# A change to a kernel

A Trainium2 kernel in raw Bass. Each change is traced through the code before it is run; then its result is given, and at the end why.

## The inputs

From the reference program:

~~~python
D_MODEL = 1024
BATCH = 1
SEQ = 256
DEPTH = 1
EPS = 1e-6
GDN_HEADS = 4
GDN_DK = 128
GDN_DV = 128
CONV_K = 4
CHUNK = 64
SWA_HEADS = 8
SWA_DH = 64
DILATED_BRANCHES = ((128, 1), (512, 4), (2048, 16))
SWA_BLOCK = 128
REL_BUCKETS = 32
REL_MAX_DIST = 2048
N_EXPERTS = 32
TOP_K = 4
D_FF = D_MODEL
SWIGLU_LIMIT = 7.0
SWIGLU_ALPHA = 1.702
MOE_BLOCK = 256
IN_WIDTHS = (GDN_HEADS * GDN_DK, GDN_HEADS * GDN_DK, GDN_HEADS * GDN_DV, GDN_HEADS * GDN_DV,
             GDN_HEADS, GDN_HEADS, SWA_HEADS * SWA_DH, SWA_HEADS * SWA_DH, SWA_HEADS * SWA_DH)
IN_DIM = sum(IN_WIDTHS)
CONV_DIM = 2 * GDN_HEADS * GDN_DK + GDN_HEADS * GDN_DV
MIX_WIDTH = GDN_HEADS * GDN_DV + SWA_HEADS * SWA_DH
kernel_name = 'hymba_gdn_dilated_swa_moe'
_drawn_inputs = setup_inputs
def setup_inputs(seed: int = 0) -> dict:
    key = jax.random.key(seed)
    ks = jax.random.split(key, 18)
    f32 = jnp.float32
    L = DEPTH
    nrm = jax.random.normal
    dt = jnp.exp(jax.random.uniform(ks[5], (L, GDN_HEADS), f32, math.log(1e-3), math.log(1e-1)))
    return {
        'x': nrm(ks[0], (BATCH, SEQ, D_MODEL), f32),
        'norm1_w': 1.0 + 0.05 * nrm(ks[1], (L, D_MODEL), f32),
        'w_in': nrm(ks[2], (L, D_MODEL, IN_DIM), f32) * D_MODEL ** -0.5,
        'conv_w': nrm(ks[3], (L, CONV_K, CONV_DIM), f32) * CONV_K ** -0.5,
        'a_log': jnp.log(jax.random.uniform(ks[4], (L, GDN_HEADS), f32, 1.0, 16.0)),
        'dt_bias': dt + jnp.log(-jnp.expm1(-dt)),
        'gdn_norm_w': 1.0 + 0.05 * nrm(ks[6], (L, GDN_DV), f32),
        'q_norm_w': 1.0 + 0.05 * nrm(ks[7], (L, SWA_DH), f32),
        'k_norm_w': 1.0 + 0.05 * nrm(ks[8], (L, SWA_DH), f32),
        'rel_bias': 0.5 * nrm(ks[9], (REL_BUCKETS, SWA_HEADS), f32),
        'w_out': nrm(ks[10], (L, MIX_WIDTH, D_MODEL), f32) * MIX_WIDTH ** -0.5,
        'norm2_w': 1.0 + 0.05 * nrm(ks[11], (L, D_MODEL), f32),
        'w_router': nrm(ks[12], (L, D_MODEL, N_EXPERTS), f32) * D_MODEL ** -0.5,
        'b_router': 0.01 * nrm(ks[13], (L, N_EXPERTS), f32),
        'w_gate_up': nrm(ks[14], (L, N_EXPERTS, D_MODEL, 2 * D_FF), f32) * D_MODEL ** -0.5,
        'b_gate_up': 0.01 * nrm(ks[15], (L, N_EXPERTS, 2 * D_FF), f32),
        'w_down': nrm(ks[16], (L, N_EXPERTS, D_FF, D_MODEL), f32) * D_FF ** -0.5,
        'b_down': 0.01 * nrm(ks[17], (L, N_EXPERTS, D_MODEL), f32),
    }
def setup_inputs(seed=0):
    import zlib
    import numpy as np
    out = dict(_drawn_inputs(seed))
    spreads = {}
    factors = {'k_norm_w': 4.171, 'b_gate_up': 8.0, 'b_down': 8.0}
    for name, (base, spread) in spreads.items():
        noise = np.random.default_rng([zlib.crc32(name.encode()), seed]).standard_normal(out[name].shape)
        drawn = base * np.exp(spread * noise) if base else spread * noise
        out[name] = __import__('jax').numpy.asarray(drawn.astype(out[name].dtype))
    for name, factor in factors.items():
        out[name] = (out[name] * factor).astype(out[name].dtype)
    return out
~~~

## The kernel

This version passes the check below. Parts that the changes do not touch are left out, as marked.

~~~python
import math
from contextlib import ExitStack
import concourse.bass as bass
import numpy as np
from concourse import mybir
ALU = mybir.AluOpType
ACT = mybir.ActivationFunctionType
AX_X = mybir.AxisListType.X
F32 = mybir.dt.float32
I32 = mybir.dt.int32
U32 = mybir.dt.uint32
P = 128
EPS = 1e-6
HG, DK = 4, 128
# ... lines 15 to 18 left out
N_EXP, TOP_K = 32, 4
LIMIT, ALPHA = 7.0, 1.702
FINE_BLOCKS = 10
LATE_BLOCKS, LAST_ORDER = 20, 24
TABLE_BLOCK = 12
SLOTS = 64
# ... lines 25 to 66 left out
GDN_SEQ = [(t, s) for kind, t, s in ORDER if kind == "gdn"]
# ... lines 68 to 71 left out
class Tally:
    def __init__(self, eng, sem):
        self.eng, self.sem, self.n = eng, sem, 0
    def mark(self, ins):
        ins.then_inc(self.sem, 1)
        self.n += 1
    def step(self, ins):
        self.mark(ins)
        self.eng.wait_ge(self.sem, self.n)
def hybrid_layer(nc, x, norm1_w, w_in, conv_w, a_log, dt_bias, gdn_norm_w, q_norm_w, k_norm_w,
                 rel_bias, w_out, norm2_w, w_router, b_router, w_gate_up, b_gate_up, w_down,
                 b_down, dist_table, out):
    S, D = x.shape[1], x.shape[2]
    T = S // P
    KT = D // P
# ... lines 87 to 89 left out
    MAXB = N_EXP + (S * TOP_K - N_EXP) // SLOTS + 1
# ... lines 91 to 93 left out
    with ExitStack() as ctx:
        def sb(name, shape, dt=F32):
            return ctx.enter_context(nc.sbuf_tensor(name, shape, dt))
        def sem(name):
            return ctx.enter_context(nc.semaphore(name))
        SLOT = 2048
# ... lines 100 to 112 left out
        qkT = sb("qkT", [P, 2, HS // 2, S])
# ... lines 114 to 121 left out
        ones = sb("ones", [P, P])
        ucum = sb("ucum", [P, P])
        ustr = sb("ustr", [P, P])
        m_in, m_out, m_tri = (gate[:, 1, P * i:P * (i + 1)] for i in range(3))
        iota_p = sb("iota_p", [P, P])
# ... lines 127 to 134 left out
        rows_sel = sb("rows_sel", [P, P])
        nrows = rows_sel[0:2 * KT, :]
        w12 = sb("w12", [P, 2 * KT])
        w2p = sb("w2p", [P, KT])
        nrm = sb("nrm", [P, 8, 32])
# ... lines 140 to 142 left out
        win_at = sb("win_at", [1, MAXB], I32)
# ... lines 144 to 153 left out
        MAT = [dict(N=mats[:, 3 * t + 0], L=mats[:, 3 * t + 1], A=mats[:, 3 * t + 2],
                    D=zpm[:, 3 * t + 0], E=zpm[:, 3 * t + 1], F=zpm[:, 3 * t + 2],
# ... lines 156 to 158 left out
        fdist = pt[0:HS, 0, 0:TW]
        dtab = pt[0:REL_BUCKETS + 1, 1, 0:TW]
        wout = store[:, REST + 4 * SLOT:REST + 8 * SLOT].rearrange("p (k n) -> p k n", n=D)
# ... lines 162 to 175 stand in the diff
        GB = qk[:, 2, 256 + T * MAXB:256 + 2 * T * MAXB].rearrange("p (t b) -> p t b", t=T)
        r3 = qk[:, 3]
        tables = store[0:N_EXP, REST - 1024:REST - 512]
        top = [r3[:, 16 * t:16 * t + 8] for t in range(T)]
# ... lines 180 to 184 left out
        rm = [RM[:, t, 0:N_EXP] for t in range(T)]
        gates = [GB[:, t, 0:N_EXP] for t in range(T)]
        share = [r3[:, 320 + 32 * t:352 + 32 * t] for t in range(T)]
# ... lines 188 to 191 left out
        more, end, beg, cnt, extra_at = (col[0:N_EXP, c:c + 1] for c in (24, 25, 26, 27, 28))
        minus_one = col[0:N_EXP, 3:4]
        within, beyond = (tables[:, 192 + P * i:192 + P * (i + 1)] for i in range(2))
        win_of, jump = r3[:, 448:480], r3[:, 480:512]
        at = [left[t][:, 0:N_EXP] for t in range(T)]
        pos4 = nrm[:, 7, 8:16]
        bank = [ctx.enter_context(nc.psum_tensor(f"bank{i}", [P, 512], F32)) for i in range(8)]
        swa_s = [bank[5], bank[6]]
        fd_dram = nc.dram_tensor("bias_by_distance", [HS, P, TW], F32, kind="Internal").ap()
        ld_x = [sem(f"ld_x{t}") for t in range(T)]
        ld_nrows, ld_w2p, ld_ba, ld_small, ld_rel = (
            sem(n) for n in ("ld_nrows", "ld_w2p", "ld_ba", "ld_small", "ld_rel"))
        ld_win = [sem(f"ld_win{i}") for i in range(4)]
        ld_first = sem("ld_first")
# ... lines 206 to 212 stand in the diff
        w12_psum, w12_ready, wr_ready = sem("w12_psum"), sem("w12_ready"), sem("wr_ready")
        x_sq, diag_ready, xT_psum, xnT_ready = sem("x_sq"), sem("diag_ready"), sem("xT_psum"), sem("xnT_ready")
        dist_psum, dist_ready, cw_ready = (sem(n) for n in ("dist_psum", "dist_ready", "cw_ready"))
        z_psum, z_evac, ba_psum = sem("z_psum"), sem("z_evac"), sem("ba_psum")
        ba_fold = sem("ba_fold")
        dec_dve, dec_act, g_ready, ug_ready = sem("dec_dve"), sem("dec_act"), sem("g_ready"), sem("ug_ready")
        gc_psum, gcrow_psum, gap_ready, e_ready = (
            sem(n) for n in ("gc_psum", "gcrow_psum", "gap_ready", "e_ready"))
        swa_sq, swa_ss, swa_root, swa_normed = sem("swa_sq"), sem("swa_ss"), sem("swa_root"), sem("swa_normed")
        qkT_psum = sem("qkT_psum")
        conv_ready, silu_ready, gsilu = sem("conv_ready"), sem("silu_ready"), sem("gsilu")
        l2_sq, l2_psum, l2_root, l2_done = sem("l2_sq"), sem("l2_psum"), sem("l2_root"), sem("l2_done")
        gdn_psum, gdn_dve, gdn_act = sem("gdn_psum"), sem("gdn_dve"), sem("gdn_act")
        s_psum, s_max, p_exp, p_ready, pt_psum, pt_ready, o_psum, o_ready = (
            sem(n) for n in ("s_psum", "s_max", "p_exp", "p_ready", "pt_psum", "pt_ready", "o_psum", "o_ready"))
        h_psum, h_ready, h_sq, h_rstd, hn_ready, hT_psum, hT_left, hT_right = (
            sem(n) for n in ("h_psum", "h_ready", "h_sq", "h_rstd", "hn_ready", "hT_psum", "hT_left", "hT_right"))
        lg_psum, lg_max, lg_exp, mask_ready, gates_ready, gT_psum, gT_ready = (
            sem(n) for n in ("lg_psum", "lg_max", "lg_exp", "mask_ready", "gates_ready", "gT_psum", "gT_ready"))
        cnt_psum, nb_ready, end_psum, rank_psum, rt_psum, rt_ready, tab_psum, tab_ready = (
            sem(n) for n in ("cnt_psum", "nb_ready", "end_psum", "rank_psum", "rt_psum", "rt_ready", "tab_psum",
                             "tab_ready"))
        w_used = sem("w_used")
        wgu_used, wdn_used = sem("wgu_used"), sem("wdn_used")
        g_min, sig_ready, act_ready, actT_psum, actT_ready = (
            sem(n) for n in ("g_min", "sig_ready", "act_ready", "actT_psum", "actT_ready"))
# ... lines 239 to 244 stand in the diff
            sem(n) for n in ("counts_ready", "off_psum", "win_ready", "pad_ready", "chosen_ready", "ch_psum",
                             "held", "xs_ready"))
        up_step, out_left, out_right, st_right = (sem(n) for n in ("up_step", "out_left", "out_right", "st_right"))
        block = ctx.enter_context(nc.Block())
# ... lines 249 to 255 stand in the diff
            if slot < 4:
                return slot * SLOT + odd * 4 * SLOT
            if slot < 8:
                return REST + (slot - 4) * SLOT + odd * 8 * SLOT
            return REST + (slot - 4) * SLOT
        def piece(j):
            at = slot_at(2 * (j % 4))
            return store[:, at:at + 2 * SLOT].rearrange("p (k n) -> p k n", n=512)
        def heads(ap, h=HG):
            return ap.rearrange("p (h n) -> p h n", h=h)
        def wide(cols, n):
            return cols.unsqueeze(2).to_broadcast([cols.shape[0], cols.shape[1], n])
        def each_head(mask):
            return mask.unsqueeze(1).to_broadcast([P, HG, P])
        def h_rows(t, k):
            return hn[:, t, k * P:(k + 1) * P]
# ... lines 272 to 288 left out
        def _(sp):
# ... lines 290 to 296 left out
            for j, c0 in enumerate(PIECES):
# ... lines 298 to 302 left out
                if j == 3:
                    sp.wait_ge(dist_ready, 1)
                    sp.dma_start(fd_dram, fdist.unsqueeze(1).to_broadcast([HS, P, TW])).then_inc(st_dist, 16)
# ... lines 306 to 310 left out
            for i in (3, 0, 1, 2):
                sp.wait_ge(z_psum, 2 * (3 if i == 3 else 4 + i) + 3)
                sp.dma_start(tile_dst(i), expert_tile(slice(0, 1), i)).then_inc(ld_tile[i], 16)
            sp.wait_ge(ld_tile[2], 16)
            sp.dma_start(tile_dst(2, 1), expert_tile(slice(1, 2), 2)).then_inc(ld_tile[2], 16)
            sp.dma_start(extra[:, D:], expert_tile(slice(1, 2), 4)[:, D:]).then_inc(ld_extra, 16)
# ... lines 317 to 319 left out
            sp.dma_start(side[:, 0:SLOT], expert_tile(slice(1, 2), 3)[:, 0:SLOT]).then_inc(ld_side, 16)
            sp.wait_ge(o_psum, 6)
            sp.wait_ge(gdn_dve, DVE_DONE[1, 12])
            sp.dma_start(tile_dst(1, 1), expert_tile(slice(1, 2), 1)).then_inc(ld_tile[1], 16)
# ... lines 324 to 326 left out
            for c in range(2):
                rows = slice(2 * N_EXP + N_EXP * c, 3 * N_EXP + N_EXP * c)
                sp.dma_start(bdn[rows, :], b_down[0][:, c * 512:(c + 1) * 512]).then_inc(ld_moe, 16)
            sp.wait_ge(pt_psum, 6)
            sp.wait_ge(gdn_dve, DVE_DONE[1, "N"])
            sp.dma_start(side[:, SLOT:], expert_tile(slice(1, 2), 3)[:, SLOT:]).then_inc(ld_tile[3], 16)
            sp.wait_ge(gdn_psum, PE_DONE[1, 13])
            sp.dma_start(tile_dst(0, 1), expert_tile(slice(1, 2), 0)).then_inc(ld_tile[0], 16)
            sp.dma_start(extra[:, 0:D], expert_tile(slice(1, 2), 4)[:, 0:D]).then_inc(ld_extra, 16)
            sp.wait_ge(w_used, 1)
            sp.dma_start(tile_dst(5), expert_tile(slice(0, 1), 5)).then_inc(ld_tile[5], 16)
            sp.wait_ge(h_psum, 2 * T)
            sp.dma_start(tile_dst(4), expert_tile(slice(0, 1), 4)).then_inc(ld_tile[4], 16)
            def expert_of(b):
                return sp.value_load(nbl[0:1, bass.ds(b, 1)], min_val=0, max_val=N_EXP - 1)
            def load_down(m, e, off):
                for hf in range(2):
                    sp.wait_ge(wdn_used, 2 * m + (2 * off + hf - 1))
                    sp.dma_start(tile_dst(4 + hf), expert_tile(bass.ds(e, 1), 4 + hf)).then_inc(ld_tile[4 + hf], 16)
            def load_early(m):
                for i in range(4):
                    sp.wait_ge(wgu_used, 4 * m + i - 3)
                    sp.wait_ge(ld_tile[i], 16 * m + 16)
                    sp.dma_start(tile_dst(i, (m + 1) % 2), expert_tile(slice(m + 1, m + 2), i)).then_inc(ld_tile[i], 16)
                for hf in range(2):
# ... lines 352 to 354 left out
                    sp.wait_ge(wdn_used, 2 * m if hf else 1)
                    sp.dma_start(tile_dst(4 + hf), expert_tile(slice(e, e + 1), 4 + hf)).then_inc(ld_tile[4 + hf], 16)
            def load_block(m, e, e_next, down_at, whole, off=0, tiled=None):
                odd = sp.value_load(parity[0:1, bass.ds(m + (off + 1), 1)], min_val=0, max_val=1)
                for half in range(2):
                    if half == down_at:
                        load_down(m, e, off)
                    if whole:
                        sp.wait_ge(wgu_used, 4 * m + (4 * off + 2 * half - 2))
# ... lines 364 to 367 left out
                    for i in (2 * half, 2 * half + 1):
                        sp.wait_ge(wgu_used, 4 * m + (4 * off + i - 3))
# ... lines 370 to 392 left out
            load_block(five_less, expert_of(five_less + 1), expert_of(three_less), 0, False, off=1, tiled=FINE_BLOCKS)
            load_block(four_less, expert_of(three_less), e_two_less, 0, False, off=1, tiled=FINE_BLOCKS + 1)
            load_block(three_less, e_two_less, e_last, 2, False, off=1, tiled=FINE_BLOCKS + 2)
            odd = sp.value_load(parity[0:1, bass.ds(three_less + 1, 1)], min_val=0, max_val=1)
# ... lines 397 to 404 stand in the diff
                sp.dma_start(out[0, t * P:(t + 1) * P, 0:512], hx[:, t, 0:512]).then_inc(st_out, 16)
            sp.wait_ge(st_out, 16 * T)
            sp.wait_ge(st_right, 16 * T)
        @block.gpsimd
        def _(pool):
# ... lines 410 to 446 left out
            for u in range(2 * T):
                pool.wait_ge(z_evac, evacuated(u + 7))
                if u < 2:
                    pool.wait_ge(l2_psum, u + 1)
# ... lines 451 to 457 stand in the diff
            act.dma_start(nrows[0:KT, :], norm1_w.rearrange("a (k p) -> (a k) p", p=P)).then_inc(ld_nrows, 16)
            act.dma_start(nrows[KT:2 * KT, :], norm2_w.rearrange("a (k p) -> (a k) p", p=P)).then_inc(ld_nrows, 16)
            act.dma_start(rel[0:REL_BUCKETS, :], rel_bias).then_inc(ld_rel, 16)
# ... lines 461 to 479 left out
            for dst, src in small:
                act.dma_start(dst, src).then_inc(ld_small, 16)
# ... lines 482 to 484 left out
            def evac(u):
                act.wait_ge(z_psum, {1: 1, 0: 2}.get(u, u + 1))
# ... lines 487 to 590 left out
            for kind, a, s in ORDER:
# ... lines 592 to 602 left out
                elif kind == "gdn":
# ... lines 604 to 611 left out
                    elif s in ACT_STAGES:
                        act.wait_ge(gdn_psum, PE_DONE[a, s])
                        dst = {3: "E", 4: "N", 5: "E", 7: "N", 8: "E", 9: "N"}[s]
# ... lines 615 to 639 left out
            def gated(b):
                act.wait_ge(g_min, b + 1)
                act.activation(sg, gt, ACT.Sigmoid, scale=ALPHA).then_inc(sig_ready, 1)
            def evacuate(b):
                act.wait_ge(SGT_psum, b + 1)
                act.copy(SGT, bank[7][:, 0:S]).then_inc(SGT_ready, 1)
            def window(b):
                at8 = act.value_load(win_at[0:1, bass.ds(b, 1)], min_val=0, max_val=KT * S * TOP_K)
                act.wait_ge(wgu_used, 4 * b)
                act.copy(xgT.rearrange("p (i h s) -> p i h s", i=4, h=2),
                         flow[:, bass.ds(at8, KT * SLOTS)].rearrange("p (s h i) -> p i h s", h=2, i=4)
                         ).then_inc(xgT_ready, 1)
            def output(b, src, dst=yb):
                act.wait_ge(wdn_used, 2 * b + 2)
                act.copy(dst, src[:]).then_inc(y_ready, 1)
            def expert_block(b):
                gated(b)
# ... lines 657 to 665 stand in the diff
                    act.wait_ge(xs_ready, 2 * pair + (2 * i + 2))
# ... lines 667 to 672 stand in the diff
            act.wait_ge(rt_psum, 1)
            for t in range(T):
                Tally(act, gT_ready).mark(act.copy(gT[t], bank[6][:, t * P:(t + 1) * P]))
            Tally(act, rmT_ready).mark(act.copy(rmT, bank[6][0:N_EXP, S:2 * S].rearrange("e (t n) -> e t n", t=T)))
            expert_block(TABLE_BLOCK)
# ... lines 678 to 686 left out
            act.copy(SGT_last, bank[6][:, 0:S]).then_inc(SGT_ready, 1)
# ... lines 688 to 695 left out
        def _(dve):
# ... lines 697 to 734 left out
            def convolve(u):
                dve.wait_ge(z_evac, evacuated(u))
                pair = (CONV_AT[u], CONV_AT[u] + 1)
# ... lines 738 to 771 left out
            for t in range(T):
                dve.wait_ge(gcrow_psum, t + 1)
                for h in range(HG):
# ... lines 775 to 779 left out
                    last = dve.scalar_tensor_tensor(out=MAT[t]["A"][:, c], in0=row, scalar=gd[:, 5, t, h:h + 1],
# ... lines 781 to 795 left out
            sr = Tally(dve, S_ready)
            def h_add(t):
                for hf in range(2):
                    dve.wait_ge(h_psum, 2 * t + hf + 1)
# ... lines 800 to 804 left out
            def router(t):
                dve.wait_ge(h_sq, t + 1)
                hrr.step(dve.reciprocal(nrm[:, 1, 2 + t:3 + t], nrm[:, 1, t:t + 1]))
                dve.wait_ge(lg_psum, t + 1)
# ... lines 809 to 815 left out
                st.mark(dve.tensor_scalar(gone[t], left[t][:, 0:N_EXP], 1e38, -ABSENT, ALU.is_gt, ALU.mult))
                lm.step(dve.tensor_scalar(nrm[:, 7, t:t + 1], top[t][:, 0:1], -1.0, None, ALU.mult))
            def place(t):
# ... lines 819 to 831 stand in the diff
                    if 8 <= a <= 10:
                        u = a - 8
                        dve.wait_ge(swa_sq, u + 1)
                        ss.mark(dve.reduce_sum(nrm[:, 2, 8 * u:8 * u + 8], heads(sc[:, u % 2], HS), AX_X))
# ... lines 836 to 879 left out
                        st.step(dve.tensor_copy(m["D"], X[:]))
# ... lines 881 to 885 left out
                        st.step(dve.tensor_copy(m["D"], Y[:]))
# ... lines 887 to 892 left out
                        gdn.mark(dve.tensor_copy(m["D"], Y[:]))
                    elif s == "K":
                        st.step(dve.tensor_tensor(heads(m["I"]), heads(Y[:]), wide(gd[:, 10, t], P), ALU.mult))
# ... lines 896 to 903 left out
                            st.mark(dve.tensor_tensor(heads(m["I"]), heads(Y[:]), wide(gd[:, 8, t], P), ALU.mult))
# ... lines 905 to 910 left out
                            gdn.mark(dve.tensor_copy(m["D"], X[:]))
                        else:
                            st.step(dve.tensor_tensor(heads(m["F"]), heads(Y[:]), wide(gd[:, 7, t], P), ALU.mult))
                            gdn.mark(dve.tensor_tensor(m["D"], X[:], m["F"], ALU.add))
# ... lines 915 to 921 left out
                        st.step(dve.tensor_tensor(heads(m["D"]), heads(m["D"]), wide(nrm[:, 6, 4 * t:4 * t + 4], P),
                                                  ALU.mult))
                        gdn.mark(dve.tensor_tensor(m["D"], m["D"], gate[:, t], ALU.mult))
# ... lines 925 to 962 left out
            dve.tensor_copy(oh_cur, oh4[:, 0:1].to_broadcast([P, SLOTS])).then_inc(oh_ready, 1)
            st.mark(dve.memset(minus_one, -1.0))
            h_add(1)
# ... lines 966 to 1000 stand in the diff
                    st.step(dve.tensor_scalar(pos4, pos4, -float(P), None, ALU.add))
                both(lambda t: dve.tensor_scalar(chosen[t], iota_p[:], pos4[:, 4 * t:4 * t + 1], None, ALU.is_equal))
                for k in range(1, TOP_K):
                    for t in range(T):
                        ins = dve.scalar_tensor_tensor(out=chosen[t], in0=iota_p[:],
                                                       scalar=pos4[:, 4 * t + k:4 * t + k + 1], in1=chosen[t],
                                                       op0=ALU.is_equal, op1=ALU.add)
                        if k == TOP_K - 1:
                            cr.mark(ins)
                        elif t:
                            st.step(ins)
                        else:
                            st.mark(ins)
            xs = Tally(dve, xs_ready)
            hold, hd = (up, sg), Tally(dve, held)
            def sorted_half(chunk, half):
                at = KT * P * chunk
                return flow[:, at:at + KT * P].rearrange("p (s k) -> p k s", k=KT)[:, 4 * half:4 * half + 4]
            def sorted_rows(chunk):
                for half in range(2):
                    dve.wait_ge(ch_psum, 16 if chunk == 7 else 2 * chunk + half + 1)
                    src, w2 = heads(bank[6 - half][:]), wide(w2p[:, 4 * half:4 * half + 4], P)
                    if chunk == 6:
                        hd.mark(dve.tensor_tensor(heads(hold[half]), src, w2, ALU.mult))
# ... lines 1025 to 1031 stand in the diff
                                            iota_p[:, 0:SLOTS].unsqueeze(1).to_broadcast([P, 2, SLOTS]),
                                            RM[:, t, bass.ds(b, 1)], GB[:, t, bass.ds(b, 1)],
                                            ALU.is_equal, ALU.mult)
                ins.then_inc(SG_ready, 1)
                if beside is not None:
                    beside()
                dve.wait_ge(wgu_used, 4 * b + 4)
                dve.tensor_scalar(gt, bank[4][:], LIMIT, None, ALU.min).then_inc(g_min, 1)
                dve.tensor_scalar(up, bank[5][:], LIMIT, -LIMIT, ALU.min, ALU.max).then_inc(up_step, 1)
                dve.wait_ge(up_step, 2 * b + 1)
                dve.wait_ge(g_min, b + 1)
                dve.scalar_tensor_tensor(out=up, in0=up, scalar=1.0, in1=gt, op0=ALU.add,
                                         op1=ALU.mult).then_inc(up_step, 1)
                if not last:
                    dve.tensor_copy(oh_cur, oh4[:, bass.ds(b + 1, 1)].to_broadcast([P, SLOTS])
                                    ).then_inc(oh_ready, 1)
                dve.wait_ge(up_step, 2 * b + 2)
                dve.wait_ge(sig_ready, b + 1)
                dve.tensor_tensor(gt.rearrange("q (c r) -> q r c", c=4), up.rearrange("q (r c) -> q r c", c=4),
                                  sg.rearrange("q (r c) -> q r c", c=4), ALU.mult).then_inc(act_ready, 1)
                dve.wait_ge(actT_psum, b + 1)
# ... lines 1053 to 1060 stand in the diff
            for half in range(2):
                xs.mark(dve.tensor_copy(sorted_half(6, half), heads(hold[half])))
            dve.wait_ge(xs_ready, 16)
            with dve.Fori(FINE_BLOCKS, TABLE_BLOCK) as b:
# ... lines 1065 to 1113 left out
        def _(pe):
# ... lines 1115 to 1148 left out
            def unit(u, ks=range(KT), cs=(0, 1)):
                if ks[0] or cs[0]:
                    dst = bank[z_bank(u)]
                elif u in LATE_UNITS:
                    take_shared(("z", u, None))
                    dst = bank[z_bank(u)]
                else:
                    dst = ring_bank(u)
# ... lines 1157 to 1229 left out
            def project(i, ks):
                t, hf = divmod(i, 2)
                for k in ks:
                    lhsT = mix_gdn[:, k] if k < HG else mix_swa[:, k - HG]
                    last = mm(bank[H_BANK[i]][:], lhsT[:, t * P:(t + 1) * P],
                              wout[:, k, hf * 512:(hf + 1) * 512], start=k == HG, stop=k == HG - 1)
                return last
            def add_residual(t, hf):
                mm(bank[2 * t + hf][:], ident[:], hx[:, t, 512 * hf:512 * (hf + 1)], start=True, stop=False,
                   skip_group_check=True)
            def add_mixture(t):
                pe.wait_ge(gT_ready, t + 1)
                for hf in range(2):
                    rows = slice(2 * N_EXP + N_EXP * hf, 3 * N_EXP + N_EXP * hf)
                    mm(bank[2 * t + hf][:], gT[t][rows, :], bdn[rows, :], start=False, stop=False,
                       skip_group_check=True)
# ... lines 1246 to 1264 left out
            def ranks(t):
                pe.wait_ge(mask_ready, t + 1)
                ins = mm(bank[7][:, 32 * t:32 * t + N_EXP], ustr[:], mask[t], start=t == 0, stop=True,
                         skip_group_check=True)
                if t == 0:
                    ins = mm(bank[7][:, 32:64], ones[:], mask[0], start=False, stop=False, skip_group_check=True)
# ... lines 1271 to 1279 stand in the diff
                    halved = ("y", a, None) in ORDER
                    if kind == "y":
                        unit(a, range(KT // 2))
# ... lines 1283 to 1299 left out
                if kind == "f":
                    pe.wait_ge(swa_normed, a + 1)
                    dst = ring_bank(f"f{a}")
# ... lines 1303 to 1326 left out
                if kind == "gdn":
                    t, m = a, MAT[a]
                    X, Y, Z = bank[2 * t], bank[2 * t + 1], bank[4]
                    at = GDN_SEQ.index((t, s))
                    before = [q for q in GDN_SEQ[:at] if q[0] == t]
                    if before:
                        pe.wait_ge(gdn_dve, DVE_DONE[before[-1]])
                        if ACT_DONE[before[-1]]:
                            pe.wait_ge(gdn_act, ACT_DONE[before[-1]])
# ... lines 1336 to 1338 left out
                    def product(dst, lhsT, rhs, start=True, stop=True):
                        for h in range(HG):
                            c = slice(h * P, (h + 1) * P)
                            last = mm(dst[:, c], lhsT(h) if callable(lhsT) else lhsT[:, c],
                                      rhs(h) if callable(rhs) else rhs[:, c], start=start, stop=stop)
                        return last
                    def flip(dst, src):
                        for h in range(HG):
                            c = slice(h * P, (h + 1) * P)
                            last = tp(dst[:, c], src(h) if callable(src) else src[:, c], ident[:])
# ... lines 1349 to 1398 left out
                if kind == "S":
# ... lines 1400 to 1402 left out
                    for i in range(2 if g >= 2 else 4):
                        r = i % 2
                        pair, qt0, n = (g - 2, 1, S) if g >= 2 else (2 * g + i // 2, 0, P)
# ... lines 1406 to 1444 left out
            for t in range(T):
                ins = mm(bank[3][0:N_EXP, 0:1], mask[t], ones[:, 0:1], start=t == 0, stop=t == T - 1)
            Tally(pe, cnt_psum).mark(ins)
            add_residual(0, 1)
# ... lines 1449 to 1461 stand in the diff
                    pe.wait_ge(chosen_ready, T * c + T)
                if isinstance(c, int) and c == 7:
                    pe.wait_ge(held, half + 1)
                elif not isinstance(c, int) or c:
                    pe.wait_ge(xs_ready, 2 * c + (half - 1))
                for i in range(4):
                    for t in range(T):
                        ins = mm(bank[6 - half][:, i * P:(i + 1) * P], h_rows(t, 4 * half + i), chosen[t],
                                 start=t == 0, stop=t == T - 1)
                ins.then_inc(ch_psum, 1)
            def combine(final=False, ts=range(T)):
                turned, y = (SGT_last, yb_last) if final else (SGT, yb)
                for t in ts:
                    for hf in range(2):
                        last = mm(bank[2 * t + hf][:], turned[SLOTS * hf:SLOTS * (hf + 1), t * P:(t + 1) * P],
                                  y[SLOTS * hf:SLOTS * (hf + 1), :], start=False, stop=False,
                                  skip_group_check=True)
                        if final:
                            last.then_inc(acc_done, 1)
# ... lines 1481 to 1503 left out
            def block_tables():
                pe.wait_ge(tab_ready, 7)
                for t in range(T):
                    c = slice(t * MAXB, (t + 1) * MAXB)
                    mm(bank[6][:, c], rmT[:, t], oh, start=True, stop=False)
                    mm(bank[6][:, c], ones[0:N_EXP, :], ohr, start=False, stop=True)
                    mm(bank[6][:, 128 + t * MAXB:128 + (t + 1) * MAXB], gT[t][0:N_EXP, :], oh,
                       start=True, stop=True)
# ... lines 1512 to 1519 stand in the diff
                for c, (dst, hf, c0) in enumerate(order):
                    mm(dst[SLOTS * hf:SLOTS * (hf + 1), :], oh_cur[N_EXP * c:N_EXP * (c + 1), :],
                       bgu[N_EXP * c:N_EXP * (c + 1), :], start=True, stop=False)
                for k in range(KT):
                    if k % 4 == 0:
                        pe.wait_ge(ld_tile[k // 2], 16 * (b + 1))
                    elif k % 4 == 2 and not whole:
# ... lines 1527 to 1537 stand in the diff
                    if k in beside:
                        beside[k]()
            def turn_gates(b, dst=bank[7]):
# ... lines 1541 to 1544 left out
            def turn_act(b):
                pe.wait_ge(act_ready, b + 1)
                for c in range(4):
# ... lines 1548 to 1560 stand in the diff
                last = last_at is not None
                dst, turned = (bank[5], actT_last) if last else (bank[7], actT)
                at = last_at if last else slot_at(8)
                early = isinstance(b, int) and b < 2
                if early and (b, half) == (1, 0):
                    pe.wait_ge(ld_extra, 32)
# ... lines 1567 to 1574 stand in the diff
                    c = (f % 4) * P + (f // 4) * SLOTS
                    for hf in range(2):
                        ins = mm(dst[SLOTS * hf:SLOTS * (hf + 1), :], turned[:, c:c + SLOTS],
# ... lines 1578 to 1592 stand in the diff
            def expert_block(b, odd, chunk=None):
                gate_up(b, odd)
                pe.wait_ge(y_ready, b)
                combine()
                rest(b, chunk)
            def later_block(b, odd, tiled=None):
                gate_up(b, odd, whole=tiled is None, tiled=tiled)
                pe.wait_ge(y_ready, b)
                combine()
                rest(b)
            def table_block(b, odd):
                turn_tables()
                gate_up(b, odd, whole=True, beside={1: later_blocks, 3: block_rows, 5: block_tables})
                pe.wait_ge(y_ready, b)
# ... lines 1607 to 1610 left out
            def last_two(b, odd):
                gate_up(b, odd, tiled=FINE_BLOCKS + 2)
                pe.wait_ge(y_ready, b)
                combine()
                turns(b)
                gate_up(b + 1, 1 - odd, tiled=FINE_BLOCKS + 3)
                down(b, 0)
# ... lines 1618 to 1637 stand in the diff
            expert_block(FINE_BLOCKS - 2, 0, 5)
            expert_block(FINE_BLOCKS - 1, 1, 6)
            with pe.Fori(FINE_BLOCKS // 2, TABLE_BLOCK // 2) as pair:
                later_block(2 * pair, 0)
# ... lines 1642 to 1677 left out
~~~

## The check

Each version is built for the chip and then run in the instruction-level simulator with its race detector on. The run must end, and the outputs must be finite and agree with the reference within bounds. A version can fail by a data race, a semaphore race, a deadlock, NaN or inf, wrong values, a read of memory that it has not written, or a refusal by the build. The simulator fills memory that was never written with NaN and refuses most reads of bytes that still belong to an earlier tile. The race detector takes semaphore waits and drains, with what follows from them, as order. Queue order serves between TensorE's matmuls and transposes, except in the row-tile case below; on another engine it does not order a compute instruction's write after an earlier compute instruction's read, whatever the distance. It also counts as data races, when nothing orders them, two engines on one PSUM bank and 32-partition quadrant, reads included; two matmuls from different row tiles of one tiling mode into one bank and quadrant; and two Pool instructions in which different Q7 cores both read or both write the same 16 partitions, the cores being counted from each operand's start partition. A wait on an engine's compute instruction covers its earlier compute instructions. Most reads of SBUF or PSUM bytes last written under another tensor's name are refused, padding included.

## Change 1, to the kernel above

~~~diff
--- before.py
+++ after.py
@@ -162,14 +162,15 @@
         bgu = store[:, REST - 512:REST]
         cv = flow[:, 2 * T * D + 2 * SLOT:].rearrange("p (m n) -> p m n", n=512)
         pad, xgT, gt, up, sg, actT = (cv[:, m] for m in range(6))
+        xgT_second = pad
         qk = qkT[:].rearrange("p a b s -> p (a b s)").rearrange("p (m n) -> p m n", n=512)
         actT_last, SGT_last, yb_last = pad, xgT[:, 0:S], sg
         yb = qk[:, 0]
         wr = yb[:, 0:KT * N_EXP].rearrange("p (k e) -> p k e", e=N_EXP)
         bdn = store[:, REST - 1024:REST - 512]
         SGT = qk[:, 1, 0:S]
-        SEL = qk[:, 1, S:S + T * SLOTS].rearrange("p (t s) -> p t s", t=T)
-        chosen = [qk[:, 1, S:S + P], rows_sel[:]]
+        SEL = [qk[:, 1, S:S + P], rows_sel[:]]
+        chosen = SEL
         oh_cur = qk[:, 1, S + T * SLOTS:S + T * SLOTS + SLOTS]
         SG = qk[:, 2, 0:T * 2 * SLOTS].rearrange("p (t s) -> p t s", t=T)
         RM = qk[:, 2, 256:256 + T * MAXB].rearrange("p (t b) -> p t b", t=T)
@@ -206,7 +207,7 @@
         ld_wout, ld_wr, ld_moe = sem("ld_wout"), sem("ld_wr"), sem("ld_moe")
         ld_tile = [sem(f"ld_tile{i}") for i in range(6)]
         ld_extra, ld_side = sem("ld_extra"), sem("ld_side")
-        ld_end = [sem(f"ld_end{i}") for i in range(3)]
+        ld_end = [sem(f"ld_end{i}") for i in range(4)]
         st_dist, ld_bias, st_out = sem("st_dist"), sem("ld_bias"), sem("st_out")
         consts, rel_one = sem("consts"), sem("rel_one")
         dve_step, act_step, pool_step = sem("dve_step"), sem("act_step"), sem("pool_step")
@@ -239,6 +240,7 @@
         nbl_psum, rmT_ready, gT_made = sem("nbl_psum"), sem("rmT_ready"), sem("gT_made")
         S_ready, SG_ready, oh_ready, SGT_psum, SGT_ready = (
             sem(n) for n in ("S_ready", "SG_ready", "oh_ready", "SGT_psum", "SGT_ready"))
+        first_ready = sem("first_ready")
         xgT_psum, xgT_ready, y_ready, acc_done, out_ready = (
             sem(n) for n in ("xgT_psum", "xgT_ready", "y_ready", "acc_done", "out_ready"))
         counts_ready, off_psum, win_ready, pad_ready, chosen_ready, ch_psum, held, xs_ready = (
@@ -249,7 +251,7 @@
         win = w_in[0].rearrange("(k p) n -> p k n", p=P)
         PIECES = [512, 0, 1024, C_SWA, C_SWA + 512, C_SWA + 1024, C_GATE]
         CONV_AT = {1: 4, 2: 6, 3: 0, 4: 2, 5: 8, 6: 10}
-        H_BANK, TURN_BANK = [1, 0, 5, 6], [1, 0, 2, 3]
+        H_BANK, TURN_BANK, FIRST_BANK = [1, 0, 5, 6], [1, 0, 2, 3], [6, 2]
         L2_SQ = [sc[:, 0], sc[:, 1], a1m[:, 2], a1m[:, 3]]
         L2_BANK = [2, 3, 0, 1]
         def slot_at(slot, odd=0):
@@ -397,8 +399,8 @@
             dst, src = [tile_dst(i, odd) for i in range(2)], [expert_tile(bass.ds(e_last, 1), 4 + i) for i in range(2)]
             sp.wait_ge(wgu_used, 4 * three_less + 6)
             sp.dma_start(dst[0], src[0]).then_inc(ld_end[0], 16)
-            for i in range(2):
-                c = slice(i * SLOT, (i + 1) * SLOT)
+            for i, (f, n) in enumerate(((0, 2), (2, 1), (3, 1))):
+                c = slice(f * D, (f + n) * D)
                 sp.dma_start(dst[1][:, c], src[1][:, c]).then_inc(ld_end[1 + i], 16)
             for t in range(T):
                 sp.wait_ge(out_left, t + 1)
@@ -451,7 +453,7 @@
                 else:
                     pool.wait_ge(swa_ss, u - 1)
                 sq.mark(pool.tensor_tensor(sc[:, u % 2], zswa[:, u], zswa[:, u], ALU.mult))
-            pool.wait_ge(lg_psum, T)
+            pool.wait_ge(wgu_used, 8)
             Tally(pool, pad_ready).mark(pool.memset(pad, 0.0))
         @block.scalar
         def _(act):
@@ -657,9 +659,16 @@
                 evacuate(b)
                 window(b + 1)
                 output(b, bank[7])
-            act.wait_ge(pad_ready, 1)
+            gated(0)
+            evacuate(0)
+            output(0, bank[7])
+            gated(1)
+            evacuate(1)
             act.wait_ge(win_ready, 1)
-            with act.Fori(0, FINE_BLOCKS // 2) as pair:
+            act.wait_ge(xs_ready, 4)
+            window(2)
+            output(1, bank[7])
+            with act.Fori(1, FINE_BLOCKS // 2) as pair:
                 for i in range(2):
                     gated(2 * pair + i)
                     evacuate(2 * pair + i)
@@ -667,6 +676,7 @@
                     window(2 * pair + (i + 1))
                     output(2 * pair + i, bank[7])
             act.wait_ge(xs_ready, 16)
+            act.wait_ge(pad_ready, 1)
             with act.Fori(FINE_BLOCKS, TABLE_BLOCK) as b:
                 expert_block(b)
             act.wait_ge(gT_psum, 1)
@@ -819,13 +829,15 @@
                 dve.wait_ge(rank_psum, t + 1)
                 st.step(dve.scalar_tensor_tensor(out=rm[t], in0=bank[7][:, 32 * t:32 * t + N_EXP], scalar=ABSENT,
                                                  in1=gone[t], op0=ALU.add, op1=ALU.add))
-                sr.mark(dve.tensor_scalar(SEL[:, t, :], iota_p[:, 0:SLOTS], rm[t][:, 0:1], None, ALU.is_equal))
+                sr.mark(dve.tensor_tensor(SEL[t].rearrange("p (b s) -> p b s", b=2),
+                                          iota_p[:, 0:SLOTS].unsqueeze(1).to_broadcast([P, 2, SLOTS]),
+                                          wide(rm[t][:, 0:2], SLOTS), ALU.is_equal))
             def shares(t):
                 dve.wait_ge(lg_exp, t + 1)
                 st.step(dve.tensor_tensor(share[t], ex[t], mask[t], ALU.mult))
                 st.step(dve.reduce_sum(nrm[:, 7, 2 + t:3 + t], share[t], AX_X))
                 st.step(dve.reciprocal(nrm[:, 7, 4 + t:5 + t], nrm[:, 7, 2 + t:3 + t]))
-                st.mark(dve.tensor_scalar(gates[t], share[t], nrm[:, 7, 4 + t:5 + t], None, ALU.mult))
+                st.step(dve.tensor_scalar(gates[t], share[t], nrm[:, 7, 4 + t:5 + t], None, ALU.mult))
             n_exp = 0
             for kind, a, s in ORDER:
                 if kind == "z":
@@ -966,35 +978,41 @@
             h_right(1)
             router(1)
             place(1)
-            w2_wide = w2p[:].rearrange("p (h i) -> p i h", i=4).unsqueeze(3).to_broadcast([P, 4, 2, SLOTS])
-            def turned_rows():
-                return dve.tensor_tensor(xgT.rearrange("p (i h s) -> p i h s", i=4, h=2),
-                                         bank[6][:].rearrange("p (i h s) -> p i h s", i=4, h=2), w2_wide, ALU.mult)
-            dve.wait_ge(cnt_psum, 1)
-            st.step(dve.tensor_copy(cnt, bank[3][0:N_EXP, 0:1]))
-            st.step(dve.tensor_scalar(within, ones[0:N_EXP, :], cnt, float(SLOTS), ALU.mult, ALU.min))
-            Tally(dve, counts_ready).mark(dve.scalar_tensor_tensor(out=beyond, in0=ones[0:N_EXP, :], scalar=cnt,
-                                                                   in1=within, op0=ALU.mult, op1=ALU.subtract))
+            fr = Tally(dve, first_ready), Tally(dve, xgT_ready)
+            def turned_rows(b, half):
+                dve.wait_ge(xgT_psum, half + 1)
+                fr[half].mark(dve.tensor_tensor((xgT_second if b else xgT).rearrange("p (i h s) -> p i h s", i=4, h=2)[:, :, half],
+                                                heads(bank[FIRST_BANK[half]][:])[:, :, SLOTS * b:SLOTS * (b + 1)],
+                                                wide(w2p[:, 4 * half:4 * half + 4], SLOTS), ALU.mult))
             dve.wait_ge(ld_w2p, 16)
-            dve.wait_ge(xgT_psum, 1)
-            turned_rows().then_inc(xgT_ready, 1)
+            for half in range(2):
+                turned_rows(0, half)
             shares(1)
-            dve.wait_ge(off_psum, 1)
-            Tally(dve, win_ready).mark(dve.tensor_scalar(win_at[0:1, 0:N_EXP], bank[7][0:1, 96:96 + N_EXP], float(KT),
-                                                         None, ALU.mult))
-            st.step(dve.tensor_copy(win_of, bank[7][:, 96:96 + N_EXP]))
-            st.step(dve.scalar_tensor_tensor(out=jump, in0=bank[7][:, 128:128 + N_EXP], scalar=-float(SLOTS),
-                                             in1=win_of, op0=ALU.add, op1=ALU.subtract))
+            def counts():
+                for half in range(2):
+                    turned_rows(1, half)
+                dve.wait_ge(cnt_psum, 1)
+                st.step(dve.tensor_copy(cnt, bank[3][0:N_EXP, 0:1]))
+                st.step(dve.tensor_scalar(within, ones[0:N_EXP, :], cnt, float(SLOTS), ALU.mult, ALU.min))
+                Tally(dve, counts_ready).mark(dve.scalar_tensor_tensor(out=beyond, in0=ones[0:N_EXP, :], scalar=cnt,
+                                                                       in1=within, op0=ALU.mult, op1=ALU.subtract))
             def both(f):
                 st.mark(f(0))
                 st.step(f(1))
-            both(lambda t: dve.scalar_tensor_tensor(out=at[t], in0=rm[t], scalar=float(SLOTS), in1=jump,
-                                                    op0=ALU.is_ge, op1=ALU.mult))
-            both(lambda t: dve.tensor_tensor(at[t], at[t], rm[t], ALU.add))
-            both(lambda t: dve.scalar_tensor_tensor(out=at[t], in0=at[t], scalar=-1.0, in1=win_of, op0=ALU.mult,
-                                                    op1=ALU.subtract))
-            both(lambda t: dve.max(top[t], at[t]))
-            both(lambda t: dve.tensor_scalar(pos4[:, 4 * t:4 * t + 4], top[t][:, 0:4], -1.0, None, ALU.mult))
+            def positions():
+                dve.wait_ge(off_psum, 1)
+                Tally(dve, win_ready).mark(dve.tensor_scalar(win_at[0:1, 0:N_EXP], bank[6][0:1, 96:96 + N_EXP], float(KT),
+                                                             None, ALU.mult))
+                st.step(dve.tensor_copy(win_of, bank[6][:, 96:96 + N_EXP]))
+                st.step(dve.scalar_tensor_tensor(out=jump, in0=bank[6][:, 128:128 + N_EXP], scalar=-float(SLOTS),
+                                                 in1=win_of, op0=ALU.add, op1=ALU.subtract))
+                both(lambda t: dve.scalar_tensor_tensor(out=at[t], in0=rm[t], scalar=float(SLOTS), in1=jump,
+                                                        op0=ALU.is_ge, op1=ALU.mult))
+                both(lambda t: dve.tensor_tensor(at[t], at[t], rm[t], ALU.add))
+                both(lambda t: dve.scalar_tensor_tensor(out=at[t], in0=at[t], scalar=-1.0, in1=win_of, op0=ALU.mult,
+                                                        op1=ALU.subtract))
+                both(lambda t: dve.max(top[t], at[t]))
+                both(lambda t: dve.tensor_scalar(pos4[:, 4 * t:4 * t + 4], top[t][:, 0:4], -1.0, None, ALU.mult))
             cr = Tally(dve, chosen_ready)
             def choose(chunk):
                 if chunk:
@@ -1025,7 +1043,7 @@
                     else:
                         xs.mark(dve.tensor_tensor(sorted_half(chunk, half), src, w2, ALU.mult))
             def expert_block(b, last=False, chunk=None, beside=None):
-                if chunk is not None:
+                if chunk:
                     choose(chunk)
                 for t in range(T):
                     ins = dve.tensor_scalar(SG[:, t, :].rearrange("p (a s) -> p a s", a=2),
@@ -1053,8 +1071,14 @@
                 dve.tensor_copy(actT_last if last else actT, bank[4][:]).then_inc(actT_ready, 1)
                 if chunk is not None:
                     sorted_rows(chunk)
-            for b in range(FINE_BLOCKS):
-                expert_block(b, chunk={0: 0, 1: 1, 2: 2, 4: 3, 6: 4, 8: 5, 9: 6}.get(b))
+            expert_block(0, beside=counts)
+            positions()
+            choose(0)
+            expert_block(1, chunk=0)
+            choose(1)
+            sorted_rows(1)
+            for b in range(2, FINE_BLOCKS):
+                expert_block(b, chunk={2: 2, 4: 3, 6: 4, 8: 5, 9: 6}.get(b))
             choose(7)
             sorted_rows(7)
             dve.wait_ge(held, 2)
@@ -1271,9 +1295,9 @@
                 rk.mark(ins)
             def gather(t, ks=range(KT)):
                 for k in ks:
-                    c = (k % 4) * P + (k // 4) * SLOTS
-                    ins = mm(bank[6][:, c:c + SLOTS], h_rows(t, k), SEL[:, t, :], start=(t, k) == (0, 0),
-                             stop=t == T - 1, skip_group_check=True)
+                    c = (k % 4) * P
+                    ins = mm(bank[FIRST_BANK[k // 4]][:, c:c + P], h_rows(t, k), SEL[t],
+                             start=t == 0 and k % 4 == 0, stop=t == T - 1, skip_group_check=True)
                 return ins
             for kind, a, s in ORDER:
                 if kind in "yz":
@@ -1449,13 +1473,16 @@
             gather(0, range(5, KT))
             pe.wait_ge(hn_ready, T)
             pe.wait_ge(S_ready, T)
-            gather(1).then_inc(xgT_psum, 1)
+            for half in range(2):
+                gather(1, range(4 * half, 4 * half + 4)).then_inc(xgT_psum, 1)
             def offsets():
                 before = ustr[0:N_EXP, 0:N_EXP]
+                pe.wait_ge(first_ready, 2)
+                pe.wait_ge(xgT_ready, 2)
                 pe.wait_ge(counts_ready, 1)
-                mm(bank[7][:, 96:96 + 2 * N_EXP], within, ustr[0:N_EXP, 0:2 * N_EXP], start=True, stop=False,
+                mm(bank[6][:, 96:96 + 2 * N_EXP], within, ustr[0:N_EXP, 0:2 * N_EXP], start=True, stop=False,
                    skip_group_check=True)
-                Tally(pe, off_psum).mark(mm(bank[7][:, 128:128 + N_EXP], beyond, before, start=False, stop=True,
+                Tally(pe, off_psum).mark(mm(bank[6][:, 128:128 + N_EXP], beyond, before, start=False, stop=True,
                                             skip_group_check=True))
             def chunk_half(c, half):
                 if half == 0:
@@ -1512,8 +1539,9 @@
                 ins = mm(bank[6][:, 256:256 + MAXB], rep4[:], oh, start=True, stop=True)
                 Tally(pe, tab_psum).mark(ins)
             def gate_up(b, odd, whole=False, tiled=None, beside={}):
-                first = isinstance(b, int) and b == 0
-                if first:
+                early = isinstance(b, int) and b < 2
+                rows = xgT_second if early and b else xgT
+                if early and not b:
                     pe.wait_ge(ld_moe, 16 * 6)
                 pe.wait_ge(oh_ready, b + 1)
                 order = [(bank[4], 0, 0), (bank[4], 1, 512), (bank[5], 0, 1024), (bank[5], 1, 1536)]
@@ -1527,11 +1555,13 @@
                         pe.wait_ge(ld_tile[k // 2], 16 * tiled if tiled else 16 * (b + 1))
                     if k == 6 and isinstance(b, int) and b == 1:
                         pe.wait_ge(ld_side, 16)
-                    if k == 0:
+                    if early and k == 0:
+                        pe.wait_ge(first_ready, b + 1)
+                    elif k == (4 if early else 0):
                         pe.wait_ge(xgT_ready, b + 1)
                     c = (k % 4) * P + (k // 4) * SLOTS
                     for dst, hf, c0 in order:
-                        ins = mm(dst[SLOTS * hf:SLOTS * (hf + 1), :], xgT[:, c:c + SLOTS],
+                        ins = mm(dst[SLOTS * hf:SLOTS * (hf + 1), :], rows[:, c:c + SLOTS],
                                  store[:, slot_at(k, odd) + c0:slot_at(k, odd) + c0 + 512], start=False, stop=k == KT - 1)
                     if k % 2:
                         ins.then_inc(wgu_used, 1)
@@ -1548,13 +1578,12 @@
                     ins = tp(bank[4][:, c * P:(c + 1) * P], gt[:, c * P:(c + 1) * P], ident[:])
                 ins.then_inc(actT_psum, 1)
             def turns(b, chunk=None):
-                early = isinstance(b, int) and b == 0
                 turn_gates(b)
-                if chunk is not None and not early:
+                if chunk is not None:
                     chunk_half(chunk, 0)
                 turn_act(b)
                 if chunk is not None:
-                    chunk_half(chunk, 0 if early else 1)
+                    chunk_half(chunk, 1)
                 pe.wait_ge(actT_ready, b + 1)
                 pe.wait_ge(SGT_ready, b + 1)
             def down(b, half, last_at=None):
@@ -1567,8 +1596,8 @@
                 elif not last:
                     pe.wait_ge(ld_tile[4 + half], 16 * b if half == 0 and not early else 16 * (b + 1))
                 for f in range(4 * half, 4 * half + 4):
-                    if last and f in (0, 4, 6):
-                        pe.wait_ge(ld_end[max(0, f // 2 - 1)], 16)
+                    if last and f in (0, 4, 6, 7):
+                        pe.wait_ge(ld_end[(0, 4, 6, 7).index(f)], 16)
                     w = store[:, at + f * D:at + (f + 1) * D]
                     if early and (b, half) == (1, 0):
                         w = extra[:, f * D:(f + 1) * D]
@@ -1578,15 +1607,12 @@
                                  w[:, hf * 512:(hf + 1) * 512], start=f == 0, stop=f == KT - 1)
                 ins.then_inc(wdn_used, 1)
             def rest(b, chunk=None):
-                early = isinstance(chunk, int) and chunk == 0
                 turns(b, chunk)
                 down(b, 0)
-                if early:
-                    chunk_half(0, 1)
-                if isinstance(chunk, int) and chunk == 6:
-                    chunk_half(7, 0)
-                    chunk_half(7, 1)
-                    chunk = 7
+                if isinstance(chunk, int) and chunk in (0, 6):
+                    chunk += 1
+                    chunk_half(chunk, 0)
+                    chunk_half(chunk, 1)
                 down(b, 1)
                 if chunk is not None:
                     pe.wait_ge(xs_ready, 14 if isinstance(chunk, int) and chunk == 7 else 2 * chunk + 2)
@@ -1618,20 +1644,21 @@
                 turn_gates(b + 1, bank[6])
                 turn_act(b + 1)
                 down(b, 1)
-                pe.wait_ge(y_ready, b + 1)
-                combine(ts=(0,))
                 pe.wait_ge(actT_ready, b + 2)
                 down(b + 1, 0, last_at=slot_at(0, odd))
                 down(b + 1, 1, last_at=slot_at(0, odd))
-                combine(ts=(1,))
+                pe.wait_ge(y_ready, b + 1)
+                combine(ts=(0,))
                 pe.wait_ge(SGT_ready, b + 2)
                 pe.wait_ge(y_ready, b + 2)
-                combine(final=True)
-            gate_up(0, 0, beside={3: offsets})
+                combine(final=True, ts=(0,))
+                combine(ts=(1,))
+                combine(final=True, ts=(1,))
+            gate_up(0, 0, beside={5: offsets})
             for hf in range(2):
                 add_residual(1, hf)
-            rest(0, 0)
-            expert_block(1, 1, 1)
+            rest(0)
+            expert_block(1, 1, 0)
             with pe.Fori(1, FINE_BLOCKS // 2 - 1) as pair:
                 expert_block(2 * pair, 0, pair + 1)
                 expert_block(2 * pair + 1, 1)
~~~

### Trace

1. The hunks, in order.
- `xgT_second = pad`. `SEL` becomes two [P,128] tiles, and `chosen = SEL`.
- `ld_end` has 4 semaphores; `first_ready` is new; `FIRST_BANK = [6, 2]`.
- SP splits the last down tile's second half into f = 4-5, 6 and 7.
- Pool's memset of `pad` waits `wgu_used >= 8`.
- ACT peels blocks 0 and 1, drops window(1), and moves the `pad_ready` wait.
- DVE: `SEL` covers two experts, `turned_rows` works by half and block, and `counts` and `positions` move.
- PE: `gather` uses banks 6 and 2, offsets go to bank 6, `gate_up` takes rows from `pad` for block 1, chunk 0 moves into block 1 and chunk 1 to between its two downs, and `last_two` is reordered.

2. Is `SEL` right and free? `SEL[0]` is qk columns 768..895 and `oh_cur` starts at 512+384 = 896, so they do not overlap. `SEL[1]` is `rows_sel`, once holding `nrows`. DVE writes it in place(1), after `rank_psum` and `lg_psum` waits on PE work issued long after the weight rows were turned. Column 64b+s is 1 where `rm[t][:, b] == s`, and `rm` was stepped before the read. The shapes are [P,2,64] on all three operands, all SBUF and legal on DVE.

3. Gather. k=0..3 go to bank 6 at (k%4)*128, and k=4..7 to bank 2. `start` is true at t=0 for k=0 and k=4, once per bank, which fits the Trainium skill's PSUM page: the first `first_mm` clears the whole bank's bits and the other columns then overwrite. Tile 1 accumulates. `xgT_psum` reaches 1 after bank 6 and 2 after bank 2, and `turned_rows` waits `half + 1`.

4. Is bank 2 free at k=4 of tile 0? `TURN_BANK` names bank 2 for a tile-1 turn. The call that issues k=0..4 is in left-out lines; only `gather(0, range(5, KT))` is printed, after ranks and counts. If the hidden call follows the router matmuls of tile 1, the evacuation of bank 2 has been waited for. Its position cannot be seen, so this stays a residual risk.

5. `turned_rows` arithmetic. The output `[:, :, half]` of (i h s) lands at i*128+half*64, which is the column `c` that `gate_up` reads for k=4*half+i. The source is columns 64b..64b+63 of each 128-column group, [P,4,64]; the weight is `w2p[:, 4*half:...]` after `ld_w2p`.

6. Is `pad` written safely? DVE writes it in `counts`. The old gate for the Pool memset was `lg_psum` T, and DVE waited that in router(1). PE reads it in gate_up(1) after `first_ready >= 2` at k=0 and `xgT_ready >= 2` at k=4. Pool zeroes it after `wgu_used >= 8`, the last pair of block 1, so both orders hold.

7. Can a window read `pad` before it is zero? `pad` starts at flow column 4096+4096 = 8192, row 1024. The first ACT loops run window(2) to window(10). Window 10 ends at most at row 640+64 = 704. Window 11 comes after `pad_ready`. Closed.

8. Sorted rows for the windows. window(2) reaches row 192 at most and needs chunks 0 and 1, so `xs_ready >= 4`. At pair=1, i=0, window(3) ends by row 256 and waits 4. At i=1, window(4) ends by 320 and waits 6. At pair=4, i=1 the wait is 12 and the limit is 704 of 768 rows.

9. `xgT_ready` has two writers: DVE gives 1 and 2, ACT's window(2) gives 3. Can 3 come early? window(2) waits `wgu_used >= 8`, and PE reached that only past `xgT_ready >= 2`. Ordered.

10. Offsets at k=5 of gate_up(0): PE waits `first_ready` 2, `xgT_ready` 2 and `counts_ready` 1. DVE reaches `counts` right after SG, before its `wgu_used >= 4` wait, so there is no cycle. Those waits also cover the reads of bank 6 (first half), bank 2 (second half) and bank 3 (`cnt`). So `start=True` on bank 6, and `add_residual(1, hf)` on banks 2 and 3, follow their readers. The second offset matmul adds on columns 128..159, which the first wrote.

11. Bank 6 onward. `positions` reads it on DVE, and `chosen_ready` comes later on the same engine. chunk_half(0,0) waits `chosen_ready >= 2`. chunk_half(0,1) writes bank 5 after `act_ready >= 2`. chunk_half(1,0) waits `chosen_ready >= 4` and `xs_ready >= 1`; half 1 waits 2. gate_up(2) follows `xs_ready >= 4`.

12. `chosen` overwrites. choose(0) follows DVE's `xgT_psum >= 2`, so all gather reads are done. choose(1) follows sorted_rows(0), which waited `ch_psum` 2. choose(2) follows sorted_rows(1), which waited 4. `if chunk:` skips a second choose(0).

13. Deadlock through blocks 0 and 1. PE rest(0) needs gated(0) and evacuate(0), which ACT runs without `pad_ready`. In block 1, PE runs chunk 0, then down(1,0), then chunk 1, then down(1,1). DVE supplies choose(1) after `ch_psum` 2. ACT's `xs_ready >= 4` needs only PE and DVE work that does not wait on window(2) or output(1). gate_up(2) then gets `xgT_ready` 3, and `y_ready` 2 follows `wdn_used` 4. No cycle.

14. Does the delayed `positions` find its data? `RM` and `nrm` are untouched by block 0. The place of `left` is left out, so its life across block 0 cannot be confirmed. `gates` is now stepped, which SG(0) needs at once.

15. Do flow writes meet `extra` or `side`? Chunks 0 and 1 are now stored later than before, and chunk 1 only after down(1,0) on PE. Nothing moves earlier.

16. The tail. `ld_end` 1, 2 and 3 carry f=4-5, 6 and 7, and `(0, 4, 6, 7).index(f)` matches. `acc_done` still counts t=0 twice, then t=1 twice. combine(ts=(1,)) touches banks 2 and 3 while outputs read 0 and 1. `yb` and `SGT` survive, since the last block uses `yb_last` and `SGT_last`. The last down's bank 5 was released by `act_ready`.

17. Weighing. No printed line gives a failure. The riskiest printed access is block 1's read of `pad`, closed by `first_ready`/`xgT_ready` before it and `wgu_used >= 8` after it. What remains is the hidden early gather into bank 2 and the hidden home of `left`. A data race would be the likeliest failure; the forecast is a pass.

Verdict before the run: it passes the check (chance of passing: 77 in 100).

### Result

The version passed the check.

## Why change 1 passed

A near version failed with a data race:

~~~text
RaceCondition: Single-core race (core 0)
READ(qkT) without proper synchronization with prior op WRITE(qkT) which is DVE instruction #252, but this READ is only synchronized with DVE instructions through #251.
Prior Instruction I-2090 : DVE TensorScalarPtr wait:S[dve_step]>=118 out=[dt.float32@qkT_set+1424:[[2048, 128], [1, 32]]] in=[dt.float32@qkT_set+1888:[[2048, 128], [1, 32]], dt.float32@nrm_set+229:[[256, 128], [1, 1]]] op0=AluOpType.mult reverse0=False op1=AluOpType.bypass reverse1=False apply_transpose=False is_tensor_scalar_addr=False is_scalar_tensor_tensor=False is_tensor_tensor_scan=False negate_second_output=False  update:S[dve_step]++1
[cut]
~~~

From that version to this one:

~~~diff
--- before.py
+++ after.py
@@ -838,5 +838,5 @@
                 st.step(dve.reduce_sum(nrm[:, 7, 2 + t:3 + t], share[t], AX_X))
                 st.step(dve.reciprocal(nrm[:, 7, 4 + t:5 + t], nrm[:, 7, 2 + t:3 + t]))
-                st.mark(dve.tensor_scalar(gates[t], share[t], nrm[:, 7, 4 + t:5 + t], None, ALU.mult))
+                st.step(dve.tensor_scalar(gates[t], share[t], nrm[:, 7, 4 + t:5 + t], None, ALU.mult))
             n_exp = 0
             for kind, a, s in ORDER:
~~~

`GB[:, 1, 0]` is a per-partition scalar of block 0's second `SG` instruction. `gates[1]` writes it at the end of `shares(1)`.

Before the change, `shares(1)` was followed by `st.step(dve.tensor_copy(win_of, ...))` and further `st.step` calls, before `expert_block(0)`. A step waits for the whole `dve_step` count, so those calls also covered a write that was only `st.mark`ed. The change moves them into `positions()`, after block 0, and puts `counts` beside block 0 after both `SG` instructions. Nothing printed then waits between `gates[1]` and `SG`.

The near version shows this. Its prior write is at `qkT` element 1424 = 1024 + 256 + 96 + 48, which is `gates[1]` with `MAXB` = 48. Its inputs are `share[1]` at 1536 + 352 = 1888 and `nrm` at 7 × 32 + 5 = 229. The reader is cut off; it is likely the `SG` instruction for t = 1, synchronized only through DVE #251 while the write is #252.

The one differing line, `st.step(dve.tensor_scalar(gates[t], ...))`, adds the wait. The message gives the checker's rule: DVE queue order does not order this read. The Trainium skill's VectorE page likewise says the DRAIN does not make a same-engine read-after-write safe. Whether the near version would read stale data on a chip is not run.

The trace in hindsight. The forecast was right. Step 14 decided it: "`gates` is now stepped, which SG(0) needs at once" is the real risk and the line that closes it. It is only a remark there, without the removed `st.step` calls that once covered the write, and step 17 ranks the `pad` read as riskiest instead. Steps 4 and 14 rested on left-out lines: the early gather into bank 2 and the home of `left`. The pass settles both for this checker; it settles nothing about the chip.

To carry over. When a block of stepped instructions moves past a consumer on the same VectorE queue, find each earlier write that was only marked and relied on those steps, scalar operands such as `GB` included, and check that a wait still stands before its first read.
